# A change to a kernel

A Trainium2 kernel in raw Bass. Each change is traced through the code before it is run; then its result is given, and at the end why.

## The inputs

From the reference program:

~~~python
D_MODEL = 2048
BATCH = 1
SEQ = 256
DEPTH = 1
GRID_W = 64
CTX_LEN = 256
EPS = 1e-6
RWKV_HEADS = 16
RWKV_HEAD = 64
RWKV_DIM = RWKV_HEADS * RWKV_HEAD
DECAY_LORA = 96
AAA_LORA = 96
GATE_LORA = 256
N_DIR = 2
DECAY_SCALE = math.exp(-0.5)
LNX_EPS = 64e-5
MLA_HEADS = 16
Q_LORA = 512
KV_LORA = 512
QK_NOPE = 128
QK_ROPE = 64
V_HEAD = 128
ROPE_THETA = 10000.0
ATTN_SCALE = (QK_NOPE + QK_ROPE) ** -0.5
Q_BLOCK = 128
D_FF = 5632
CONV_W = 3
N_BRANCH = 2
RWKV_IN = 3 * RWKV_DIM + N_DIR * DECAY_LORA + N_DIR * AAA_LORA + GATE_LORA
MLA_IN = Q_LORA + KV_LORA + QK_ROPE
GATE_IN = N_BRANCH * D_MODEL
D_IN = RWKV_IN + MLA_IN + GATE_IN
RWKV_SPLITS = [RWKV_DIM, 2 * RWKV_DIM, 3 * RWKV_DIM,
               3 * RWKV_DIM + N_DIR * DECAY_LORA,
               3 * RWKV_DIM + N_DIR * (DECAY_LORA + AAA_LORA)]
DEPTH_2 = 2
D_MIX = D_MODEL
SSD_WIDTH = D_MIX // 2
SSD_HEAD_DIM = 64
SSD_HEADS = SSD_WIDTH // SSD_HEAD_DIM
SSD_GROUPS = 2
SSD_STATE = 128
SSD_CONV = 4
def setup_inputs(seed=0):
    out = dict(first_inputs(seed))
    for name, value in second_inputs(seed + 1).items():
        if name != "x":
            out[name + "_2"] = value
    return out
def setup_inputs(seed=0):
    import zlib
    import numpy as np
    out = dict(_drawn_inputs(seed))
    spreads = {}
    factors = {'norm_mix_pre': 4.386,
     'norm_mix_post': 7.419,
     'norm_ffn_pre': 6.316,
     'norm_ffn_post': 8.0,
     'rwkv_k_k': 6.653,
     'rwkv_k_a': 5.606,
     'rwkv_lnx_w': 8.0,
     'rwkv_lnx_b': 7.663,
     'mla_q_norm': 8.0,
     'mla_kv_norm': 8.0,
     'gate_b': 8.0,
     'ffn_conv_b': 8.0,
     'norm_w_2': 3.899,
     'ssd_conv_b_2': 4.838,
     'ssd_norm_w_2': 6.78,
     'cfm_conv_b_2': 8.0,
     'cfm_ln_w_2': 8.0,
     'cfm_ln_b_2': 8.0,
     'att_q_norm_w_2': 8.0,
     'att_k_norm_w_2': 8.0,
     'att_lambda_q1_2': 8.0,
     'att_lambda_k1_2': 8.0,
     'att_lambda_q2_2': 5.026,
     'att_lambda_k2_2': 3.764,
     'att_subln_w_2': 8.0,
     'ssd_d_2': 64.0}
    for name, (base, spread) in spreads.items():
        noise = np.random.default_rng([zlib.crc32(name.encode()), seed]).standard_normal(out[name].shape)
        drawn = base * np.exp(spread * noise) if base else spread * noise
        out[name] = __import__('jax').numpy.asarray(drawn.astype(out[name].dtype))
    for name, factor in factors.items():
        out[name] = (out[name] * factor).astype(out[name].dtype)
    return out
~~~

## The kernel

This version passes the check below. Parts that the changes do not touch are left out, as marked.

~~~python
import math
from contextlib import ExitStack, contextmanager
import numpy as np
import concourse.bass as bass
from concourse import mybir
F32 = mybir.dt.float32
ACT = mybir.ActivationFunctionType
ALU = mybir.AluOpType
AX = mybir.AxisListType.X
P = 128
T = 256
D = 2048
# ... lines 13 to 118 left out
    at, out = 0, {}
# ... lines 120 to 124 left out
COL2, N_COL2 = _places(COLS_2)
def _pack_columns(a):
    pad = lambda v: np.concatenate([v, np.zeros((v.shape[0], P - v.shape[1]), np.float32)], 1).reshape(-1)
    mu = a['rwkv_mu'][0]
    o = 3 * R_DIM
    wb = a['ffn_conv_w'][0]
    parts = {
        'w0': a['rwkv_w0'][0], 'a0': a['rwkv_a0'][0], 'k_k': a['rwkv_k_k'][0], 'k_a': a['rwkv_k_a'][0],
        'r_k': a['rwkv_r_k'][0], 'lnx_w': a['rwkv_lnx_w'][0], 'lnx_b': a['rwkv_lnx_b'][0],
        'mu_r': mu[:R_DIM], 'mu_kv': mu[R_DIM:o], 'mu_wa': pad(mu[o:o + 4 * DLORA].reshape(4, DLORA)),
        'mu_g': mu[o + 4 * DLORA:], 'b_ada': a['b_ada'][0], 'mix_pre': a['norm_mix_pre'][0],
        'mix_post': a['norm_mix_post'][0], 'ffn_pre': a['norm_ffn_pre'][0], 'ffn_post': a['norm_ffn_post'][0],
        'q_norm': a['mla_q_norm'][0], 'kv_norm': a['mla_kv_norm'][0], 'gate_b': a['gate_b'][0],
        'conv_w': wb, 'conv_b': a['ffn_conv_b'][0]}
    return np.concatenate([_columns(np.asarray(parts[n]).reshape(-1)) for n, _ in COLS], 1)
def _pack_columns_2(a, l):
    twice = lambda v: np.concatenate([v, v])
    rep = lambda v: np.repeat(v, 64)
    wide = lambda v: np.broadcast_to(v[None, :], (P, v.shape[0]))
    lam = np.zeros((P, 4), np.float32)
    for n, k in enumerate(('att_lambda_q1_2', 'att_lambda_k1_2', 'att_lambda_q2_2', 'att_lambda_k2_2')):
        lam[:64, n] = a[k][l]
    parts = {
        'norm': a['norm_w_2'][l], 's_conv_w': a['ssd_conv_w_2'][l], 's_conv_b': a['ssd_conv_b_2'][l],
        's_norm': a['ssd_norm_w_2'][l], 'c_conv_w': a['cfm_conv_w_2'][l], 'c_conv_b': a['cfm_conv_b_2'][l],
        'ln_w': a['cfm_ln_w_2'][l], 'ln_b': a['cfm_ln_b_2'][l], 'qn_w': twice(a['att_q_norm_w_2'][l]),
        'kn_w': twice(a['att_k_norm_w_2'][l]), 'subln': a['att_subln_w_2'][l], 's_d': rep(a['ssd_d_2'][l])}
    cols = []
    for n, _ in COLS_2:
        if n == 'lam':
            cols.append(lam)
        elif n == 'dt_b':
            cols.append(wide(a['ssd_dt_bias_2'][l]))
        elif n == 'a_log':
            cols.append(wide(a['ssd_a_log_2'][l]))
# ... lines 160 to 166 stand in the diff
def _constants():
    i = np.arange(P)
    c = {}
    c['ident'] = np.eye(P)
    c['ones'] = np.ones((P, P))
    c['halves'] = (i[:, None] // 64 == i[None, :] // 64).astype(float)
    def rot(half):
        m = np.zeros((P, P))
        for j in range(P):
            if j % (2 * half) < half:
                m[j + half, j] = -1
# ... lines 178 to 184 stand in the diff
    pos = np.where(j[:, None] < 32, (t // 64)[None, :], (t % 64)[None, :]).astype(np.float32)
    ang = pos * f[j % 16][:, None]
# ... lines 187 to 193 stand in the diff
    c['causal'] = np.stack([fwd, bwd], 1)
    to_mid = np.stack([i <= 63, i >= 63], 1).astype(float)
    j = np.arange(P + 1)[None, :]
    c['sums'] = np.stack([i[:, None] < j, i[:, None] >= j], 1) - to_mid[:, :, None]
    head = lambda n: 2 * n + i // 64
    c['heads'] = np.stack([head(n)[:, None] == np.arange(16)[None, :] for n in range(8)], 1)
    c['fold'] = i[:, None] % 32 == np.arange(2)[None, :]
    future = np.where(i[:, None] >= i[None, :], 0.0, -1e30)
    c['future3'] = np.concatenate([future, np.zeros((P, P)), future], 1)
    return np.concatenate([np.asarray(c[n], np.float32).reshape(P, -1) for n, _ in CONSTS], 1)
class Line:
    def __init__(self, sem):
        self.sem, self.count, self.turn = sem, {}, {}
    def _value(self, key):
        n = self.count.get(key, 0)
        if key in self.turn:
            i, per = self.turn[key]
            return i * per + n
        return n
    def up(self, eng, by=1):
        key = ('inc', id(eng))
        self.count[key] = self.count.get(key, 0) + by
        return by
    def now(self, eng):
        return self._value(('inc', id(eng)))
    def due(self, eng, by=1):
        key = ('wait', id(eng))
        self.count[key] = self.count.get(key, 0) + by
        return self._value(key)
@contextmanager
def turns(eng, n, per):
    with eng.Fori(0, n) as i:
        before = {}
        for line, k in per.items():
            for role in ('inc', 'wait'):
# ... lines 229 to 238 left out
def build_program(nc, A, out):
    ctx = ExitStack()
    with ctx:
# ... lines 242 to 247 left out
        small = ctx.enter_context(nc.sbuf_tensor("small", [P, 64], F32))
# ... lines 249 to 327 left out
        class Banks:
            def __init__(self, name, make=line):
                self.full = [make(f"{name}_full{h}") for h in range(2)]
                self.free = [make(f"{name}_free{h}") for h in range(2)]
            def per(self, k=1):
                return {x: k for x in self.full + self.free}
        def column_block(pe, b, half, ktiles, moving, subs=((0, 128), (128, 128), (256, 128), (384, 128)), extra=None,
                         before=(), last_bank=None):
# ... lines 336 to 365 left out
        def rms(X, chunks, width, feats, sq, rstd, bank=0):
# ... lines 367 to 373 left out
            def pe(p):
                for c in range(chunks):
                    if c % step == 0:
                        p.wait_ge(squared.sem, squared.due(p))
                    mm = M.matmul(ps[:, bank, 0:width], C('ones'), sq[:, c], start=(c == 0), stop=(c == chunks - 1))
# ... lines 379 to 403 left out
        csil = small[:, 0:32].rearrange("p (k s) -> p k s", s=2)
        xin = [view(TMP + 4096, DC, T), view(TMP, DC, T)]
        craw = small[:, 32:64]
# ... lines 407 to 431 left out
        win = Banks("win")
        both = lambda kc: hh[:, :, kc, :]
        lat = lambda kc: hL[:, kc, :]
        def front_pe(p):
# ... lines 436 to 447 left out
            def fold(g):
                p.wait_ge(con_in.sem, 32)
                p.wait_ge(row_ready.sem, g + 1)
                for n in range(4):
                    mm = M.matmul(ps[:, 7, 2 * n:2 * n + 2], rows[:, g % 2, n * P:(n + 1) * P], C('fold'),
# ... lines 453 to 471 left out
            def norm_sum(q):
                p.wait_ge(con_in.sem, 32)
                p.wait_ge(sq_sum.sem, 2 - q)
                for c in range(4):
                    mm = M.matmul(ps[:, 5 + q, 0:T], C('ones'), xsq[q][:, c], start=(c == 0), stop=(c == 3))
                mm.then_inc(norm_mm.sem, 1)
            def block(g, left):
# ... lines 479 to 487 left out
                fold(g)
# ... lines 489 to 500 left out
        def front_act(a):
            a.wait_ge(c_in.sem, 16)
            S.activation(small[:, 0:32], craw, ACT.Sigmoid).then_inc(c_sig.sem, c_sig.up(a))
# ... lines 504 to 527 left out
        def front_dve(v):
# ... lines 529 to 532 left out
            V.tensor_tensor(small[:, 0:32], small[:, 0:32], craw, ALU.mult).then_inc(dve_step.sem, dve_step.up(v))
# ... lines 534 to 646 left out
        def late_rows(p):
            p.wait_ge(late_summed.sem, late_summed.due(p, 4 * LATE))
            for b in range(LATE // 4):
                q = 32 * (b % 4)
                mm = M.matmul(ps[q:q + 32, 4 + b // 4, :], C('ones')[:, 0:32], part[:, b], start=True, stop=True,
                              tile_position=(0, q))
            mm.then_inc(late_row_mm.sem, 1)
        def late_columns(p):
            p.wait_ge(late_row_in.sem, 2)
            for g in range(4):
                for s in range(4):
                    mm = M.matmul(ps[:, 4, (4 * g + s) * 4:(4 * g + s) * 4 + 4], late_row[:, g, s * P:(s + 1) * P],
                                  C('ident')[:, 0:P:32], start=True, stop=True)
# ... lines 660 to 679 left out
        def win_pe(p):
            def key_sums():
                p.wait_ge(cq_in.sem, 1)
                rms_k[0](p)
                M.matmul(ps[:, 2, 0:T], C('rot_mla'), kpe[:, T:2 * T], start=True, stop=True)\
# ... lines 685 to 729 left out
        def win_dve(v):
# ... lines 731 to 760 left out
            V.tensor_tensor(kr, ps[:, 2, 0:T], C('sin_mla'), ALU.mult).then_inc(dve_step.sem, dve_step.up(v))
            V.tensor_tensor(kpe[:, T:2 * T], kpe[:, T:2 * T], C('cos_mla'), ALU.mult)\
# ... lines 763 to 786 left out
        UNITS = ("qr", "qn0", "qn1", "kn0", "kn1", "rot", "kn2", "kn3", "v0", "v1", "v2", "v3")
        BY_DVE = ("qr", "kn0", "rot", "kn2", "v1")
        BY_ACT = ("qn0", "qn1", "kn1", "kn3", "v0", "v2", "v3")
        BETWEEN = (("qr", "qn0", "qn1"), ("kn0", "kn1", "rot"), ("kn2", "kn3", "v0"), ("v1", "v2", "v3"))
# ... lines 791 to 803 left out
        def mla_pe(p):
            slot_of = {}
            def unit(g, u):
# ... lines 807 to 812 left out
                if u == "rot":
                    wait_unit_in(p, g, "qr")
                    for c in range(2):
                        mm = M.matmul(ps[:, bank, c * T:(c + 1) * T], C('rot_mla'), qraw[:, c], start=True, stop=True)
# ... lines 817 to 845 left out
            def scores(g, h):
                e, b, b0 = 64 * (h % 2), g % 2, score_banks(g, h)
                wait_unit_in(p, g, "rot" if h < 2 else "kn2")
# ... lines 849 to 864 left out
            def turn_over(g, h):
# ... lines 866 to 869 left out
                for qt in range(2):
                    for kt in range(4):
                        mm = M.transpose(ps[:, 2 + qt, kt * P:(kt + 1) * P], pr[:, h % 2, qt, kt * P:(kt + 1) * P],
                                         C('ident'))
# ... lines 874 to 955 left out
        def mla_dve(v):
            def unit_move(g, u):
# ... lines 958 to 960 left out
                if u == "qr":
                    V.tensor_copy(qraw[:], pair).then_inc(unit_dve.sem, 1)
                    wait_unit_in(v, g, u)
                    V.tensor_tensor(qr[:, b], qraw[:], over(C('cos_mla'), 2, T), ALU.mult)\
                        .then_inc(dve_step.sem, dve_step.up(v))
                elif u == "rot":
                    v.wait_ge(dve_step.sem, dve_step.now(v))
                    V.tensor_tensor(qraw[:], pair, over(C('sin_mla'), 2, T), ALU.mult)\
# ... lines 969 to 1058 left out
        one_less = small[:, 0:RC]
# ... lines 1060 to 1195 left out
        def rw_pe(p):
            vtok = lambda n, x, h: kv[:, RC + n % 2 * HF + h % 4,
                                      n // 4 * T + x * P + h // 4 * 64:n // 4 * T + x * P + h // 4 * 64 + 64]
            def values():
                p.wait_ge(rw_zero.sem, 3)
                for g in range(8):
# ... lines 1202 to 1204 left out
                    for c in range(2):
                        for t in range(2):
                            at = g // 4 * T + t * P
                            mm = M.transpose(ps[:, bank, (2 * c + t) * P:(2 * c + t + 1) * P],
                                             kv[:, RC + g % 4 * 2 + c, at:at + P], C('ident'))
# ... lines 1210 to 1260 left out
            def turn_over(n):
                p.wait_ge(ev['p_in'], 2 * n + 2)
                p.wait_ge(ev['kt_ready'], n + 1)
                for k, src in enumerate((BT, KT)):
# ... lines 1265 to 1270 left out
                    for x in range(2):
                        for c in range(HF):
                            mm = M.transpose(ps[:, 6 - 2 * k + x, c * P:(c + 1) * P],
                                             src[:, n % 2, c, x * P:x * P + P], C('ident'))
# ... lines 1275 to 1820 left out
        bm = Banks("merge")
# ... lines 1822 to 1842 left out
                unit_tiles.setdefault(n, []).append((slot, filled[slot].count['wait', id(p)]))
# ... lines 1844 to 1924 left out
        def merge_pe(p):
            def by_head(src, mmline):
                for n in range(4):
                    mm = M.matmul(ps[:, n, :], C('halves'), src[:, 2 * n:2 * n + 2].rearrange("p c t -> p (c t)"),
# ... lines 1929 to 1977 left out
        def merge_act(a):
# ... lines 1979 to 2005 left out
            def first_products(half):
                full[half] += 1
                a.wait_ge(bm.full[half].sem, full[half])
                S.copy(first_of[:, half], banks_of(half)[:, :, 0, 0]).then_inc(first_in.sem, 1)
            for b in range(EARLY_BLOCKS):
                first_products(GATE_HALF[b])
# ... lines 2012 to 2015 left out
            for half in OUT_HALF + RWKV_HALF:
                first_products(half)
# ... lines 2018 to 2086 left out
        def again(name):
            return Line(spent_left.pop())
# ... lines 2089 to 2104 left out
        warm = small[:, 48:50]
        x_back = line("x_back")
        nb = {n: again(f"norm_{n}") for n in ("coefs xs sq acc sum var root h2 x_new hb hx ff_acc").split()}
        bw, bf = Banks("out", again), Banks("ffn", again)
        def wait(eng, name, n=1):
# ... lines 2110 to 2114 left out
        def out_pe(p, ktiles, moving, before, second=None, squares=4):
# ... lines 2116 to 2120 left out
            for c in range(4):
                M.matmul(ps[:, 0, 0:T], C('ones'), sq4[:, 0, c], start=(c == 0), stop=False)
            wait(p, "sq", squares)
            for c in range(4):
                mm = M.matmul(ps[:, 0, 0:T], C('ones'), sq4[:, 3, c], start=False, stop=(c == 3))
# ... lines 2126 to 2206 left out
        conv_ready, gelu_ready, gv_in = again("ff_conv"), again("ff_gelu"), again("gv_in")
# ... lines 2208 to 2211 left out
        h2_scaled, h2_in, t_in4 = again("h2_scaled"), again("h2_in"), again("t_in4")
        s_in, p1_in = again("s_in"), again("p1_in")
# ... lines 2214 to 2235 left out
        def ffn_pe(p):
# ... lines 2237 to 2240 left out
            for c in range(4):
                mm = M.matmul(ps[:, 7, 0:T], C('ones'), sq4[:, 0, c], start=(c == 0), stop=(c == 3))
# ... lines 2243 to 2258 left out
        t_down, s_down, batch_mm, op1_in, quarters_in, d_p1, d_sq, d_scaled, d_acc = (again(f"down_{n}") for n in (
# ... lines 2260 to 2266 left out
        def down_pe(p):
# ... lines 2268 to 2306 left out
            for c in range(2):
                M.matmul(ps[:, 6, 0:T], C('ones'), dsq[:, 0, c], start=(c == 0), stop=False)
            p.wait_ge(d_sq.sem, DOWN_PAIRS)
            for c in range(2):
                mm = M.matmul(ps[:, 6, 0:T], C('ones'), dsq[:, 1, c], start=False, stop=(c == 1))
# ... lines 2312 to 2504 left out
        qk = pj[:, 20:28]
# ... lines 2506 to 2513 left out
        sqa = view(31232, 8, T)
# ... lines 2515 to 2522 left out
        N = {n: again(f"b2_{n}") for n in (
            "dt_mm z_in lnd dt_in a_in v_mm xs_mm cb_mm "
            "conv silu glu_s glu taps taps_pool ea "
            "bc_mm diff dec dmul y_mm y_out v_in xs_in").split()}
        hX = view(16384, DC, T)
        def norm2_pe(p):
            wait(p, "acc")
            for c in range(4):
                mm = M.matmul(ps[:, 4, 0:T], C('ones'), sq4[:, 0, c], start=(c == 0), stop=(c == 3))
            mm.then_inc(nb["sum"].sem, nb["sum"].up(p))
        def norm2_act(a, l):
            if l == 0:
                a.sem_inc(mb.free[0].sem, mb.free[0].up(a))
                a.sem_inc(mb.free[1].sem, mb.free[1].up(a))
            for g in range(4):
                wait(a, "x_new")
                for c in range(4 * g, 4 * g + 4):
                    ins = S.activation(hX[:, c], xT[:, c], ACT.Copy, scale=K2(l, 'norm', c))
                ins.then_inc(nb["hx"].sem, nb["hx"].up(a))
                S.activation(sq4[:, g], xT[:, 4 * g:4 * g + 4], ACT.Square).then_inc(nb["sq"].sem, nb["sq"].up(a))
            wait(a, "var")
            S.activation(rsx, rsx, ACT.Sqrt).then_inc(nb["root"].sem, nb["root"].up(a))
        def square_sums(v, *groups):
            for g in groups:
                V.tensor_tensor(sq4[:, 0], sq4[:, 0], sq4[:, g], ALU.add).then_inc(dve_step.sem, dve_step.up(v))
                v.wait_ge(dve_step.sem, dve_step.now(v))
        def norm2_dve(v, l):
            if l == 0:
                wait(v, "sq", 3)
                square_sums(v, 1, 2)
            wait(v, "sq")
            square_sums(v, 3)
            v.sem_inc(nb["acc"].sem, nb["acc"].up(v))
            variance(v, rsx, ps[:, 4, 0:T])
            for g in range(4):
                V.tensor_tensor(hB[:, 4 * g:4 * g + 4], hX[:, 4 * g:4 * g + 4], over(rsx, 4, T), ALU.mult)\
                    .then_inc(nb["hb"].sem, nb["hb"].up(v))
# ... lines 2560 to 2566 stand in the diff
        m_full, m_quarters, m_sums, m_p1, m_rows, m_small = (again(f"mix7_{n}") for n in (
            "full quarters sums p1 rows small").split())
        M_T = [view(at, HD, P) for at in (26624, 27648, 28928, 29952)]
        M_S = [[view(at + 1024 * i, HD, P) for i in range(4)] for at in (36096,)] +\
            [[view(at, HD, P) for at in (40192, 41216, 42240, 25600)]]
        m_first = view(30976, 2, P)
        pair_tiles = {}
        def pair_half(k):
            return (k + 1) % 2 if k < 2 else k % 2
        def mix_pair(p, l, k):
            h, at_tile = pair_half(k), []
            def tile():
                slot = take_tile(p)
                at_tile.append((slot, filled[slot].count['wait', id(p)]))
                return quadrants(slot)
            def product(o, w, x):
                for n in range(HD):
                    mm = M.matmul(o, w[:, n], x(n), start=(n == 0), stop=(n == HD - 1))
                    if n == 0:
                        first = mm
                return first, mm
            X, Y = ps[:, 4 * h], ps[:, 4 * h + 1]
            S1, S2, S3, S4 = M_S[h]
            T1, T2, T3, T4 = M_T
            A11, A12 = tile()
            product(X[:, 0:P], A11, lambda n: hB[:, n, 0:P])[0].then_inc(slot_left.sem, slot_left.up(p))
            product(X[:, P:2 * P], A12, lambda n: hB[:, HD + n, 0:P])
            A21, A22 = tile()
            if k == 0:
                p.wait_ge(m_rows.sem, l + 1)
            product(Y[:, 3 * P:4 * P], A22, lambda n: T4[:, n])
            p.wait_ge(m_sums.sem, MPAIRS * l + k + 1)
            product(Y[:, 0:P], S1, lambda n: T1[:, n])[0].then_inc(slot_left.sem, slot_left.up(p))
            product(Y[:, P:2 * P], S3, lambda n: T3[:, n])
            product(X[:, 2 * P:3 * P], S2, lambda n: T2[:, n])
# ... lines 2602 to 2648 left out
            V.tensor_scalar(dd[:, h % 2, 0:T], ps[:, (h + 2) % 4, 0:T], acs[:, 0, h:h + 1], 0.0, ALU.subtract, ALU.min)\
                .then_inc(dve_step.sem, dve_step.up(v))
            V.tensor_scalar(dd[:, h % 2, T:T + P], ps[:, (h + 2) % 4, P:T], acs[:, 1, h:h + 1], 0.0, ALU.subtract, ALU.min)\
                .then_inc(N['diff'].sem, N['diff'].up(v))
            v.wait_ge(dve_step.sem, dve_step.now(v))
            v.wait_ge(N['diff'].sem, N['diff'].now(v))
        def mix_pe(p, l):
            block = lambda n, extra=None: column_block(p, mb, n % 2, 4, lambda kc: hB[:, kc, :], extra=extra)
            second = lambda bank: ps[:, bank, T:2 * T]
            def cumulative():
                p.wait_ge(N['z_in'].sem, N['z_in'].due(p))
                p.wait_ge(N['a_in'].sem, N['a_in'].due(p))
                o = second(4)
                M.matmul(o[:, 0:16], C('upto', 2, T)[:, 0, 0:P], av[:, 0], start=True, stop=True)
                M.matmul(o[:, 16:32], C('upto', 2, T)[:, 0, P:T], av[:, 0], start=True, stop=False)
                M.matmul(o[:, 16:32], C('upto', 2, T)[:, 1, P:T], av[:, 1], start=False, stop=True)
                p.wait_ge(at['lam_in'].sem, at['lam_in'].due(p))
                M.matmul(second(5)[:, 0:2], C('ones'), lamv[:, 0:2], start=True, stop=True)
            def sums(bank, src):
                for c in range(4):
                    M.matmul(ps[:, bank, 0:T], C('ones'), src[:, c], start=(c == 0), stop=(c == 3))
            def mean():
                p.wait_ge(N['taps'].sem, N['taps'].due(p))
                p.wait_ge(N['taps_pool'].sem, N['taps_pool'].due(p))
                sums(2, cc)
            def variance():
                p.wait_ge(lx['sq'].sem, lx['sq'].due(p))
                sums(6, csq)
            def chunkwise(bank, matrix, src, ready):
                p.wait_ge(ready.sem, ready.due(p))
                for c in range(4):
                    M.matmul(ps[:, bank + c // 2, c % 2 * T:(c % 2 + 1) * T], C(matrix), src[:, c], start=True, stop=True)
            def seven(n, extra):
                base, k = MPAIRS * l, 2 * MIX_SEVEN.index(n)
                if n == 6:
# ... lines 2684 to 2690 stand in the diff
                        p.wait_ge(m_quarters.sem, base + i - 1)
                    mix_pair(p, l, i)
            hx = lambda: wait(p, "hx")
            def hx_sum():
                norm2_pe(p)
                hx()
            column_block(p, mb, 0, 4, lambda kc: hX[:, kc, :],
                         before=([hx, hx, hx_sum, hx], [lambda: wait(p, "hx", 3), hx_sum, lambda: None, lambda: None])[l])
            wait(p, "hb", 4)
            for tau in range(2):
                for k in range(DC):
                    mm = M.matmul(ps[:, 7, tau * S_HEADS:(tau + 1) * S_HEADS], hB[:, k, tau * P:(tau + 1) * P],
                                  dtw[:, l, k, :], start=(k == 0), stop=(k == DC - 1))
            mm.then_inc(N['dt_mm'].sem, N['dt_mm'].up(p))
            p.wait_ge(mb.free[1].sem, drained_by(l, 1))
            mix_pair(p, l, 0)
            p.wait_ge(mb.free[0].sem, drained_by(l, 0))
            mix_pair(p, l, 1)
            p.wait_ge(m_quarters.sem, MPAIRS * l + 2)
            block(2)
            p.wait_ge(N['dt_in'].sem, N['dt_in'].due(p))
            block(3, cumulative)
            block(4)
            block(5)
            seven(6, mean)
# ... lines 2716 to 2724 stand in the diff
            mm.then_inc(N['v_mm'].sem, N['v_mm'].up(p))
            p.wait_ge(N['silu'].sem, N['silu'].due(p, 12))
            def xs(tau, bank):
                for c in range(8):
                    mm = M.transpose(ps[:, bank + c // 4, (c % 4) * P:(c % 4 + 1) * P],
                                     xc[:, c, tau * P:(tau + 1) * P], C('ident'))
                mm.then_inc(N['xs_mm'].sem, N['xs_mm'].up(p))
# ... lines 2732 to 2738 stand in the diff
            mm.then_inc(N['cb_mm'].sem, N['cb_mm'].up(p))
            p.wait_ge(N['v_in'].sem, N['v_in'].due(p))
            scan_sums(p, 0)
            scan_sums(p, 1)
            xs(1, 6)
        def mix_act(a, l):
            def drain_block(half, dst, extra=()):
                a.wait_ge(mb.full[half].sem, mb.full[half].due(a))
                for func, to, src in extra:
                    S.activation(to, src, func).then_inc(act_step.sem, act_step.up(a))
                S.copy(dst, ps[:, 4 * half:4 * half + 4, 0:T]).then_inc(act_step.sem, act_step.up(a))
                a.wait_ge(act_step.sem, act_step.now(a))
                a.sem_inc(mb.free[half].sem, mb.free[half].up(a))
            def chunk4(n):
                return pj[:, 4 * n:4 * n + 4]
            def first_products(*ks):
                for k in ks:
                    a.wait_ge(m_full.sem, MPAIRS * l + k + 1)
                    S.copy(m_first[:, pair_half(k)], ps[:, 4 * pair_half(k), 0:P]).then_inc(m_p1.sem, 1)
            def small_in(dst, bank):
                src = ps[:, bank, 0:T] if len(dst.shape) == 2 else\
                    ps[:, bank:bank + 2, :].rearrange("p b (c t) -> p b c t", c=2)
                to = dst if len(dst.shape) == 2 else dst.rearrange("p (b c) t -> p b c t", c=2)
# ... lines 2762 to 2767 stand in the diff
            def silu(n, chunks):
                S.activation(pj[:, n:n + chunks], pj[:, n:n + chunks], ACT.Silu).then_inc(act_step.sem, act_step.up(a))
                a.wait_ge(act_step.sem, act_step.now(a))
            mb.full[0].due(a)
            a.wait_ge(N['z_in'].sem, N['z_in'].due(a))
            S.activation(adt[:], adt[:], ACT.Exp, scale=-1.0).then_inc(act_step.sem, act_step.up(a))
            a.wait_ge(act_step.sem, act_step.now(a))
            S.activation(ea, K2(l, 'a_log', 0, 16), ACT.Exp).then_inc(N['ea'].sem, N['ea'].up(a))
            S.activation(adt[:], adt[:], ACT.Ln, bias=1.0).then_inc(N['lnd'].sem, N['lnd'].up(a))
            first_products(0, 1)
            a.wait_ge(m_quarters.sem, MPAIRS * l + 2)
            S.activation(pj[:, 4:8], pj[:, 4:8], ACT.Sigmoid).then_inc(N['glu_s'].sem, N['glu_s'].up(a))
            for n in range(2, 6):
                drain_block(n % 2, chunk4(n), [(ACT.Copy, acs[:], ps[:, 4, T:T + 32].rearrange("p (a b) -> p a b", a=2)),
                                               (ACT.Exp, lamv[:, 2:4], ps[:, 5, T:T + 2])] if n == 3 else ())
            S.activation(sqa[:, 0:4], qk[:, 0:4], ACT.Square).then_inc(at['sq'].sem, at['sq'].up(a))
            for c in XORD:
                a.wait_ge(N['conv'].sem, N['conv'].due(a))
                S.activation(xc[:, c], xc[:, c], ACT.Silu, bias=K2(l, 's_conv_b', c))\
                    .then_inc(N['silu'].sem, N['silu'].up(a))
            first_products(2)
            small_in(mean_c, 2)
            first_products(3)
            projected(6)
            S.activation(sqa[:, 4:8], qk[:, 4:8], ACT.Square).then_inc(at['sq'].sem, at['sq'].up(a))
            a.wait_ge(lx['centred'].sem, lx['centred'].due(a))
            S.activation(csq[:], cx[:], ACT.Square).then_inc(lx['sq'].sem, lx['sq'].up(a))
# ... lines 2795 to 2804 stand in the diff
            projected(9)
            silu(32, 8)
            a.wait_ge(lx['norm'].sem, lx['norm'].due(a))
            for c in range(4):
# ... lines 2809 to 2822 stand in the diff
            silu(44, 4)
        def cfm_taps(eng, step, E, l, chunks):
            for c in chunks:
                E.tensor_scalar(cc[:, c], cu[:, c], K2(l, 'c_conv_w', 4 * (CFM_K - 1) + c),
                                               K2(l, 'c_conv_b', c), ALU.mult, ALU.add)\
                    .then_inc(step.sem, step.up(eng))
                eng.wait_ge(step.sem, step.now(eng))
            for j in range(1, CFM_K):
                for c in chunks:
                    if E is G:
                        E.tensor_scalar(ctap[:, j:T], cu[:, c, 0:T - j],
                                                       K2(l, 'c_conv_w', 4 * (CFM_K - 1 - j) + c), None, ALU.mult)\
                            .then_inc(step.sem, step.up(eng))
                        eng.wait_ge(step.sem, step.now(eng))
                        E.tensor_tensor(cc[:, c, j:T], cc[:, c, j:T], ctap[:, j:T], ALU.add)\
                            .then_inc(step.sem, step.up(eng))
                        eng.wait_ge(step.sem, step.now(eng))
                        continue
                    E.scalar_tensor_tensor(cc[:, c, j:T], cu[:, c, 0:T - j],
                                                          K2(l, 'c_conv_w', 4 * (CFM_K - 1 - j) + c), cc[:, c, j:T],
                                                          ALU.mult, ALU.add)\
                        .then_inc(step.sem, step.up(eng))
                    eng.wait_ge(step.sem, step.now(eng))
        def mix_pool(g, l):
            g.wait_ge(N['glu_s'].sem, N['glu_s'].due(g))
            G.tensor_tensor(cu[:], pj[:, 0:4], pj[:, 4:8], ALU.mult).then_inc(N['glu'].sem, N['glu'].up(g))
            g.wait_ge(N['glu'].sem, N['glu'].now(g))
            cfm_taps(g, pool_step, G, l, POOL_CHUNKS)
            g.sem_inc(N['taps_pool'].sem, N['taps_pool'].up(g))
        def mix_dve(v, l):
            lam4 = K2(l, 'lam', 0, 4).rearrange("p (a b) -> p a b", b=2)
            V.tensor_tensor(lamv[:, 0:2].unsqueeze(2), lam4[:, :, 0:1], lam4[:, :, 1:2], ALU.mult)\
                .then_inc(at['lam_in'].sem, at['lam_in'].up(v))
            v.wait_ge(at['lam_in'].sem, at['lam_in'].now(v))
            mix_rows(v, l)
            mix_sums(v, l, 0)
            v.wait_ge(mb.full[0].sem, 3 * l + 1)
            V.tensor_tensor(pj[:, 0:4], ps[:, 0:4, 0:T], over(rsx, 4, T), ALU.mult).then_inc(dve_step.sem, dve_step.up(v))
            v.wait_ge(dve_step.sem, dve_step.now(v))
            v.sem_inc(mb.free[0].sem, mb.free[0].up(v))
            v.wait_ge(N['dt_mm'].sem, N['dt_mm'].due(v))
            bias = over(K2(l, 'dt_b', 0, 16), 2, S_HEADS)
            V.tensor_tensor(zdt[:], ps[:, 7, 0:32].rearrange("p (a b) -> p a b", a=2), bias, ALU.add)\
                .then_inc(N['dt_in'].sem, N['dt_in'].up(v))
            v.wait_ge(N['dt_in'].sem, N['dt_in'].now(v))
            V.tensor_scalar(adt[:], zdt[:], -1.0, None, ALU.mult).then_inc(dve_step.sem, dve_step.up(v))
            v.wait_ge(dve_step.sem, dve_step.now(v))
            V.tensor_tensor(adt[:], adt[:], zdt[:], ALU.max).then_inc(dve_step.sem, dve_step.up(v))
            v.wait_ge(dve_step.sem, dve_step.now(v))
            v.sem_inc(N['z_in'].sem, N['z_in'].up(v))
            mix_sums(v, l, 1)
            v.wait_ge(N['lnd'].sem, N['lnd'].due(v))
            v.wait_ge(N['ea'].sem, N['ea'].due(v))
            V.scalar_tensor_tensor(dtv[:], zdt[:], 0.0, adt[:], ALU.max, ALU.add)\
                .then_inc(dve_step.sem, dve_step.up(v))
            v.wait_ge(dve_step.sem, dve_step.now(v))
            V.scalar_tensor_tensor(av[:], dtv[:], -1.0, over(ea, 2, S_HEADS), ALU.mult, ALU.mult)\
                .then_inc(N['a_in'].sem, N['a_in'].up(v))
            v.wait_ge(N['a_in'].sem, N['a_in'].now(v))
            mix_quarters(v, l, 0)
            mix_quarters(v, l, 1)
            v.wait_ge(N['glu'].sem, N['glu'].due(v))
            cfm_taps(v, dve_step, V, l, [c for c in range(4) if c not in POOL_CHUNKS])
            v.sem_inc(N['taps'].sem, N['taps'].up(v))
            for n, c in enumerate(XORD):
                if n % 4 == 0:
                    block = 2 + n // 4
                    v.wait_ge(mb.free[block % 2].sem, drained_by(l, block))
                src, dst = pj[:, 8 + n], xc[:, c]
                V.tensor_scalar(dst, src, K2(l, 's_conv_w', 36 + c), None, ALU.mult)\
                    .then_inc(dve_step.sem, dve_step.up(v))
                v.wait_ge(dve_step.sem, dve_step.now(v))
                for j in range(1, 4):
                    ins = V.scalar_tensor_tensor(dst[:, j:T], src[:, 0:T - j], K2(l, 's_conv_w', 12 * (3 - j) + c),
                                                 dst[:, j:T], ALU.mult, ALU.add)
                    ready = N['conv'] if j == 3 else dve_step
# ... lines 2899 to 2905 stand in the diff
                    .then_inc(lx['centred'].sem, lx['centred'].up(v))
                v.wait_ge(lx['centred'].sem, lx['centred'].now(v))
            def normed(half):
                x, m = qk[:, 4 * half:4 * half + 4], sqa[:, 4 * half:4 * half + 4]
                small(7 + half)
                V.tensor_scalar(m, m, 1.0 / 64, EPS, ALU.mult, ALU.add).then_inc(at['ms_in'].sem, at['ms_in'].up(v))
                v.wait_ge(at['ms_in'].sem, at['ms_in'].now(v))
                v.wait_ge(at['root'].sem, at['root'].due(v))
                V.reciprocal(m, m).then_inc(dve_step.sem, dve_step.up(v))
                v.wait_ge(dve_step.sem, dve_step.now(v))
                V.scalar_tensor_tensor(x, x, K2(l, ('kn_w', 'qn_w')[half]), m, ALU.mult, ALU.mult)\
                    .then_inc(at['normed'].sem, at['normed'].up(v))
                v.wait_ge(at['normed'].sem, at['normed'].now(v))
            def layer_normed():
                small(9)
                V.tensor_scalar(rs_c, rs_c, 1.0 / 512, EPS, ALU.mult, ALU.add)\
                    .then_inc(lx['var_in'].sem, lx['var_in'].up(v))
                v.wait_ge(lx['var_in'].sem, lx['var_in'].now(v))
                v.wait_ge(lx['root'].sem, lx['root'].due(v))
                V.reciprocal(rs_c, rs_c).then_inc(dve_step.sem, dve_step.up(v))
                v.wait_ge(dve_step.sem, dve_step.now(v))
                V.tensor_tensor(cx[:], cx[:], over(rs_c, 4, T), ALU.mult).then_inc(lx['norm'].sem, lx['norm'].up(v))
# ... lines 2928 to 2934 stand in the diff
                V.tensor_tensor(x, x, m, ALU.add).then_inc(dve_step.sem, dve_step.up(v))
                v.wait_ge(dve_step.sem, dve_step.now(v))
            mix_sums(v, l, 2)
            mix_sums(v, l, 3)
            work = {2: centred, 4: lambda: normed(0), 6: lambda: normed(1), 8: layer_normed,
                    10: lambda: turned(0), 12: lambda: turned(1)}
            for k in range(2, MPAIRS):
                mix_quarters(v, l, k)
                if k + 2 < MPAIRS:
                    mix_sums(v, l, k + 2)
                if k in work:
                    work[k]()
            def steps_times_x(tau, bank):
                v.wait_ge(N['xs_mm'].sem, N['xs_mm'].due(v))
                V.tensor_tensor(
                    xdt[:, tau].rearrange("p (b h) k -> p b h k", b=2),
                    ps[:, bank:bank + 2, :].rearrange("p b (h k) -> p b h k", h=8),
                    dtv[:, tau].rearrange("p (b h) -> p b h", b=2).unsqueeze(3).to_broadcast([P, 2, 8, 64]), ALU.mult)\
                    .then_inc(dve_step.sem, dve_step.up(v))
                v.wait_ge(dve_step.sem, dve_step.now(v))
            steps_times_x(0, 0)
            v.sem_inc(N['xs_in'].sem, N['xs_in'].up(v))
            v.wait_ge(N['cb_mm'].sem, N['cb_mm'].due(v))
            for g in range(2):
                V.tensor_tensor(cbm[:, g, 0:T], ps[:, 4 + g, 0:T], C('upto', 2, T)[:, 0], ALU.mult)\
                    .then_inc(dve_step.sem, dve_step.up(v))
                V.tensor_tensor(cbm[:, g, T:T + P], ps[:, 4 + g, T:T + P], C('upto', 2, T)[:, 1, P:T], ALU.mult)\
                    .then_inc(dve_step.sem, dve_step.up(v))
                v.wait_ge(dve_step.sem, dve_step.now(v))
            scan_diff(v, 0)
            scan_diff(v, 1)
            steps_times_x(1, 6)
        def ssd_pe(p):
            p.wait_ge(N['xs_in'].sem, N['xs_in'].due(p))
            def head(h):
# ... lines 2970 to 2982 left out
        y_read, piece_done, piece_in2 = again("y_read"), again("piece_done"), again("piece_in2")
# ... lines 2984 to 3026 left out
        bo = Banks("out2")
        y_part = again("y_part")
        out_moving = lambda kc: yv[:, kc, :]
        def att_pe(p, l):
            def scores(h):
                if h >= 2:
                    p.wait_ge(at['s_max'].sem, at['s_max'].due(p))
                for c in range(2):
                    e = 64 * c
                    b = 2 * (h % 2) + c
                    M.matmul(ps[:, b, 0:P], qk[e:e + 64, 4 + h, 0:P], qk[e:e + 64, h, 0:P], start=True, stop=True)
                    mm = M.matmul(ps[:, b, P:P + T], qk[e:e + 64, 4 + h, P:T], qk[e:e + 64, h, :], start=True, stop=True)
                mm.then_inc(at['s_mm'].sem, at['s_mm'].up(p))
            def values(h):
                p.wait_ge(at['w_in'].sem, at['w_in'].due(p))
                for n in range(3):
                    mm = M.transpose(ps[:, 4 + h % 2, n * P:(n + 1) * P], wt[:, h % 2, n * P:(n + 1) * P], C('ident'))
# ... lines 3044 to 3100 left out
            def head_norms():
                p.wait_ge(at['o_in'].sem, at['o_in'].due(p))
                p.wait_ge(at['osq'].sem, at['osq'].due(p))
                for n in range(2):
                    mm = M.matmul(ps[:, 4 + n, :], C('ones'), sqa[:, 2 * n:2 * n + 2].rearrange("p c t -> p (c t)"),
# ... lines 3106 to 3122 left out
        def att_act(a, l):
            def exps(h):
                a.wait_ge(at['s_max'].sem, at['s_max'].due(a))
                b = h % 2
                for c in range(2):
                    for qt, (lo, hi) in enumerate(((0, P), (P, P + T))):
                        n = 2 * c + qt
                        ins = S.activation(sa[:, b, c, lo:hi], sa[:, b, c, lo:hi], ACT.Exp,
                                           bias=small[:, 16 * b + 4 + n:16 * b + 5 + n], scale=1.0 / 8,
                                           accum_out=small[:, 16 * b + 8 + n:16 * b + 9 + n])
# ... lines 3133 to 3150 left out
            S.activation(sqa[:, 0:4], oa[:], ACT.Square).then_inc(at['osq'].sem, at['osq'].up(a))
            a.wait_ge(at['om_in'].sem, at['om_in'].due(a))
            S.activation(sqa[:, 0:4], sqa[:, 0:4], ACT.Sqrt).then_inc(at['oroot'].sem, at['oroot'].up(a))
        def att_dve(v, l):
# ... lines 3155 to 3164 left out
            def maxes(h):
                v.wait_ge(at['s_mm'].sem, at['s_mm'].due(v))
                b = h % 2
                m = small[:, 16 * b:16 * b + 4].rearrange("p (c q) -> p c q", c=2)
# ... lines 3169 to 3175 left out
                V.tensor_scalar(small[:, 16 * b + 4:16 * b + 8], small[:, 16 * b:16 * b + 4], -1.0 / 8,
# ... lines 3177 to 3179 left out
            def mix(h):
                v.wait_ge(at['s_exp'].sem, at['s_exp'].due(v))
                b = h % 2
                r = small[:, 16 * b + 12:16 * b + 16]
                V.reciprocal(r, small[:, 16 * b + 8:16 * b + 12]).then_inc(dve_step.sem, dve_step.up(v))
# ... lines 3185 to 3205 left out
            mix(0)
            mix(1)
# ... lines 3208 to 3218 left out
            mix(2)
            mix(3)
# ... lines 3221 to 3223 left out
            V.tensor_scalar(sqa[:, 0:4].rearrange("p (b c) t -> p b c t", b=2), all4(4, 2), 1.0 / P, EPS,
# ... lines 3225 to 3231 left out
            V.reciprocal(sqa[:, 0:4], sqa[:, 0:4]).then_inc(dve_step.sem, dve_step.up(v))
            v.wait_ge(dve_step.sem, dve_step.now(v))
            V.scalar_tensor_tensor(oa[:], oa[:], lamv[:, 5:6], sqa[:, 0:4], ALU.mult, ALU.mult)\
# ... lines 3235 to 3253 left out
        stored = again("stored")
# ... lines 3255 to 3354 left out
~~~

## The check

Each version is built for the chip and then run in the instruction-level simulator with its race detector on. The run must end, and the outputs must be finite and agree with the reference within bounds. A version can fail by a data race, a semaphore race, a deadlock, NaN or inf, wrong values, a read of memory that it has not written, or a refusal by the build. The simulator fills memory that was never written with NaN and refuses most reads of bytes that still belong to an earlier tile.

## Change 1, to the kernel above

~~~diff
--- before.py
+++ after.py
@@ -160,7 +160,7 @@
         else:
             cols.append(_columns(np.asarray(parts[n]).reshape(-1)))
     return np.concatenate(cols, 1)
-CONSTS = [('ident', P), ('ones', P), ('fold', 2), ('halves', P), ('rot_mla', P), ('rot_att', P), ('cos_mla', T), ('sin_mla', T),
+CONSTS = [('ident', P), ('ones', P), ('fold', 2), ('halves', P), ('rot_mla', P), ('cos_mla', T), ('sin_mla', T),
           ('cos_att', T), ('sin_att', T), ('upto', 2 * T), ('causal', 2 * 2 * P), ('sums', 2 * (P + 1)),
           ('heads', 8 * 16), ('future3', 3 * P)]
 CON, N_CON = _places(CONSTS)
@@ -178,7 +178,7 @@
             else:
                 m[j - half, j] = 1
         return m
-    c['rot_mla'], c['rot_att'] = rot(16), rot(32)
+    c['rot_mla'] = rot(16)
     t = np.arange(T)
     f = (np.float32(10000.0) ** (-np.arange(0, 32, 2, dtype=np.float32) / np.float32(32))).astype(np.float32)
     j = i % 64
@@ -187,7 +187,7 @@
     c['cos_mla'], c['sin_mla'] = np.cos(ang), np.sin(ang)
     f2 = (1.0 / (np.float32(10000.0) ** (np.arange(0, 64, 2, dtype=np.float32) / np.float32(64)))).astype(np.float32)
     ang = t[None, :].astype(np.float32) * f2[i % 32][:, None]
-    c['cos_att'], c['sin_att'] = np.cos(ang), np.sin(ang)
+    c['cos_att'], c['sin_att'] = np.cos(ang), np.sin(ang) * np.where(i[:, None] % 64 < 32, -1.0, 1.0)
     c['upto'] = np.stack([(i[:, None] + P * s <= t[None, :]).astype(float) for s in range(2)], 1)
     fwd = np.stack([i[:, None] < i[None, :], i[:, None] <= i[None, :]], 1)
     bwd = np.stack([i[:, None] > i[None, :], i[:, None] >= i[None, :]], 1)
@@ -2560,7 +2560,7 @@
         lx = {n: again(f"cfm_{n}") for n in ("centred", "sq", "var_in", "root", "norm", "silu")}
         at = {n: again(f"att_{n}") for n in (
             "sq ms_in root normed lam_in s_mm s_max s_exp w_in t_mm t_in o_mm o_in osq om_mm om_in oroot").split()}
-        mb = Banks("mix", again)
+        mb, swapped = Banks("mix", again), again("att_swapped")
         def drained_by(l, n):
             return 1 + (2 * l + (n - 1) // 2 if n % 2 else 3 * l + n // 2 + 1)
         MPAIRS = 2 * len(MIX_SEVEN)
@@ -2684,7 +2684,7 @@
                     p.wait_ge(mb.free[0].sem, drained_by(l, 4))
                     p.wait_ge(mb.free[1].sem, drained_by(l, 5))
                 if n > 7:
-                    p.wait_ge(m_small.sem, 6 * l + n - 7)
+                    p.wait_ge(m_small.sem, 4 * l + n - 7)
                 extra()
                 for i in (k, k + 1):
                     if n > 6:
@@ -2716,9 +2716,9 @@
             seven(7, lambda: chunkwise(6, 'halves', sqa[:, 0:4], at['sq']))
             seven(8, lambda: chunkwise(2, 'halves', sqa[:, 4:8], at['sq']))
             seven(9, variance)
-            seven(10, lambda: chunkwise(2, 'rot_att', qk[:, 0:4], at['normed']))
-            seven(11, lambda: chunkwise(6, 'rot_att', qk[:, 4:8], at['normed']))
-            p.wait_ge(m_small.sem, 6 * l + 5)
+            seven(10, lambda: None)
+            seven(11, lambda: None)
+            p.wait_ge(m_small.sem, 4 * l + 3)
             for tau in range(2):
                 for c in range(4):
                     mm = M.transpose(ps[:, 2 + tau, c * P:(c + 1) * P], pj[:, 28 + c, tau * P:(tau + 1) * P], C('ident'))
@@ -2732,7 +2732,7 @@
             p.wait_ge(m_quarters.sem, MPAIRS * l + 13)
             xs(0, 0)
             p.wait_ge(m_quarters.sem, MPAIRS * l + 14)
-            p.wait_ge(m_small.sem, 6 * l + 6)
+            p.wait_ge(m_small.sem, 4 * l + 4)
             for g in range(2):
                 M.matmul(ps[:, 4 + g, 0:T], xc[:, 8 + g, 0:P], xc[:, 10 + g], start=True, stop=True)
                 mm = M.matmul(ps[:, 4 + g, T:T + P], xc[:, 8 + g, P:T], xc[:, 10 + g, P:T], start=True, stop=True)
@@ -2762,6 +2762,11 @@
                 S.copy(to, src).then_inc(m_small.sem, 1)
             def projected(n):
                 a.wait_ge(m_quarters.sem, MPAIRS * l + 2 * MIX_SEVEN.index(n) + 2)
+            def half_swaps(half):
+                a.wait_ge(at['normed'].sem, at['normed'].due(a))
+                for o in range(0, P, 32):
+                    a.dma_start(sqa[o:o + 32, 4 * half:4 * half + 4], qk[o ^ 32:(o ^ 32) + 32, 4 * half:4 * half + 4])\
+                        .then_inc(swapped.sem, 16)
             def root(line_in, x, line_out):
                 a.wait_ge(line_in.sem, line_in.due(a))
                 S.activation(x, x, ACT.Sqrt).then_inc(line_out.sem, line_out.up(a))
@@ -2795,10 +2800,14 @@
             first_products(4)
             small_in(sqa[:, 0:4], 6)
             root(at['ms_in'], sqa[:, 0:4], at['root'])
-            first_products(5, 6)
+            first_products(5)
+            half_swaps(0)
+            first_products(6)
             small_in(sqa[:, 4:8], 2)
             root(at['ms_in'], sqa[:, 4:8], at['root'])
-            first_products(7, 8)
+            first_products(7)
+            half_swaps(1)
+            first_products(8)
             small_in(rs_c, 6)
             root(lx['var_in'], rs_c, lx['root'])
             first_products(9)
@@ -2809,14 +2818,10 @@
                 S.activation(cx[:, c], cx[:, c], ACT.Silu, scale=K2(l, 'ln_w', c), bias=K2(l, 'ln_b', c))\
                     .then_inc(act_step.sem, act_step.up(a))
                 a.wait_ge(act_step.sem, act_step.now(a))
-            first_products(10)
-            small_in(sqa[:, 0:4], 2)
-            first_products(11)
+            first_products(10, 11)
             projected(10)
             silu(40, 4)
-            first_products(12)
-            small_in(sqa[:, 4:8], 6)
-            first_products(13)
+            first_products(12, 13)
             a.wait_ge(N['v_mm'].sem, N['v_mm'].due(a))
             S.copy(vT[:], ps[:, 2:4, :]).then_inc(N['v_in'].sem, N['v_in'].up(a))
             projected(11)
@@ -2899,7 +2904,7 @@
                     ins.then_inc(ready.sem, ready.up(v))
                     v.wait_ge(ready.sem, ready.now(v))
             def small(n):
-                v.wait_ge(m_small.sem, 6 * l + n - 5)
+                v.wait_ge(m_small.sem, 4 * l + n - 5)
             def centred():
                 small(6)
                 V.scalar_tensor_tensor(cx[:], over(mean_c, 4, T), -1.0 / 512, cc[:], ALU.mult, ALU.add)\
@@ -2928,7 +2933,7 @@
                 v.wait_ge(lx['norm'].sem, lx['norm'].now(v))
             def turned(half):
                 x, m = qk[:, 4 * half:4 * half + 4], sqa[:, 4 * half:4 * half + 4]
-                small(10 + half)
+                v.wait_ge(swapped.sem, 64 * (2 * l + half + 1))
                 V.tensor_tensor(m, m, over(C('sin_att'), 4, T), ALU.mult).then_inc(dve_step.sem, dve_step.up(v))
                 V.tensor_tensor(x, x, over(C('cos_att'), 4, T), ALU.mult).then_inc(dve_step.sem, dve_step.up(v))
                 v.wait_ge(dve_step.sem, dve_step.now(v))
~~~

### Trace

1. The diff, in order.
- `CONSTS` and `_constants` drop `rot_att`; `sin_att` gains a sign by partition.
- `swapped = again("att_swapped")` is one added semaphore.
- `seven`, the V and `cb` waits and `small(n)` count `m_small` at 4 per layer instead of 6.
- `seven(10)` and `seven(11)` lose their rotation matmuls into banks 2-3 and 6-7.
- `half_swaps(half)` is new: four ACT-issued DMAs from `qk` to `sqa`, each adding 16 to `swapped`.
- `mix_act` places `half_swaps(0)` after `first_products(5)` and `half_swaps(1)` after `first_products(7)`. It drops two `small_in` calls.
- `turned(half)` waits for `swapped` at `64 * (2 * l + half + 1)` instead of `small(10 + half)`.

2. Does the swap equal the old product? `rot(32)` sets `m[j + 32, j] = -1` for j % 64 < 32 and `m[j - 32, j] = 1` otherwise. The product therefore gave -x[j+32] in a low half and x[j-32] in a high one. The DMAs use o = 0, 32, 64, 96 with sources o ^ 32 = 32, 0, 96, 64. These are unsigned swaps, and the new factor -1.0 for `i % 64 < 32` supplies the sign. The only printed use of `sin_att` is `turned`, so the values agree.

3. Are the DMA operands legal? Each side is 32 partitions by 4 chunks by 256 fp32. Partitions are taken from dim 0, and the offset stays inside the tensor. Source and destination have the same dtype and both lie in SBUF. The Trainium skill's DMA page makes a DMA issued from ACT an HWDGE one and gives no objection to a plain copy. Four DMAs cover all 128 partitions, so every byte of the half in `sqa` has a writer.

4. Does the `m_small` count still fit? The remaining `small_in` calls are `mean_c` (value 1), `sqa[:, 0:4]` (2), `sqa[:, 4:8]` (3) and `rs_c` (4). `small(6)` asks 4l+1 and `small(9)` asks 4l+4. `seven(8)` asks 4l+1, `seven(11)` asks 4l+4. The V transposes into banks 2 and 3 ask 4l+3, which follows the copy of `sqa[:, 4:8]` from bank 2. The `cb` matmuls ask 4l+4. For l = 1 the values 5 to 8 continue without a gap.

5. Can the new ACT wait deadlock? `half_swaps(0)` needs `normed(0)`, which DVE runs after `mix_quarters(4)` and `mix_sums(6)`. `small(7)` and the `root` that `normed(0)` awaits come on ACT after `first_products(4)`, before the swap. PE pair 6 needs `base + i - 1` = 5 quarters, that is quarters 0-4, already done by then. `half_swaps(1)` needs `normed(1)` at k = 6; its `small(8)` and root precede `first_products(7)`. The printed lines show no cycle; the bodies of `mix_quarters` and `mix_sums` are left out.

6. Do the DMAs read and overwrite safely? `normed(half)` reads `m` and writes `x` in the instruction that increments `at['normed']`. ACT's `due` is 1 for half 0, 2 for half 1, then 3 and 4 in layer 1. DMA issue follows that write. The reciprocal's use of `m` is the same instruction, so overwriting `sqa` is ordered too. This side closes on `a.wait_ge(at['normed'].sem, at['normed'].due(a))`.

7. What does the wait in `turned(0)` prove? In layer 0 it asks `swapped` >= 64. Half 0's four DMAs together add 4 * 16 = 64. Half 1's four add another 64 to the same semaphore. The question is whether half 1 can be issued before half 0 has landed or before `turned(0)` has passed.

8. On ACT the order is `half_swaps(0)`, `first_products(6)`, `small_in`, `root`, `first_products(7)`, `half_swaps(1)`. None of these waits on `swapped`. `half_swaps(1)` waits only for `normed(1)`, which DVE runs at k = 6, while `turned(0)` runs at k = 10. Thus DVE's first wait on `swapped` comes after it released half 1. Nothing printed requires `turned(0)` before `half_swaps(1)`; ACT may have issued all eight DMAs when DVE reaches the wait.

9. Does queue order close that? The Trainium skill's DMA page says completion is not FIFO per issuing engine. It warns that two in-flight DMAs sharing one semaphore can satisfy a wait early by partial increments. Each HWDGE copy also has the unused 16 - k share posted at once. The outermost size here is 32, so k can be 16 on the stated rule, but 16 engines still finish independently. For example, three DMAs of half 0 landed (48) plus one DMA of half 1 (16) give 64 with 32 partitions of half 0 still outstanding. The wait is met by different increments.

10. What follows in data? `V.tensor_tensor(m, m, over(C('sin_att'), 4, T), ALU.mult)` would read `sqa[:, 0:4]` while a DMA writes it, and the cosine product would write `qk[:, 0:4]` while a DMA reads it. The data race is a consequence of the ambiguous wait.

11. Other trips: `turned(1)` in layer 0 asks 128, the sum of all eight DMAs, so it is exact. Layer 1's DMAs follow layer 1's `normed`, which DVE reaches after that 128. There `turned(0)` asks 192 with half 1's 64 again possibly in flight, repeating the same ambiguity; 256 is exact.

12. Does the semaphore's reuse matter? `again` pops a spent one; the lines that clear it and the remaining stock are left out, so no finding rests there.

13. Weighing: arithmetic, banks, `m_small` and progress hold. The fault is the wait for 64 (and 192), which half 1's unordered increments can satisfy in place of half 0's. In time half 0 would usually land long before, so values alone would probably be right, but the detector judges the ordering. The forecast is a semaphore race on `swapped`, with the data race on `sqa` and `qk` behind it.

Verdict before the run: it fails with a semaphore race (chance of passing: 11 in 100).

### Result

The version failed with a semaphore race.

~~~text
SemaphoreRace: DVE (I-17809) waits for semaphore $172 rw_p_mm >= 64, which can be met by Activation (I-13280) (incremented it to 16), Activation (I-13281) (incremented it to 32), Activation (I-13282) (incremented it to 48), Activation (I-13283) (incremented it to 64) and also by Activation (I-13292) (incremented it to 80), Activation (I-13293) (incremented it to 96), Activation (I-13294) (incremented it to 112), Activation (I-13295) (incremented it to 128): on hardware the wait may pass after either.
~~~

## Trying a fix

Steps 8 and 9 found this: $172, shown as `rw_p_mm`, is reused as `swapped`. I-17809 is layer 0's `turned(0)` waiting for 64; I-13280 to I-13283 are half 0's DMAs, and I-13292 to I-13295 are half 1's. Half 1 must follow half 0's landing.

~~~diff
--- before.py
+++ after.py
@@ -2765,4 +2765,6 @@
             def half_swaps(half):
                 a.wait_ge(at['normed'].sem, at['normed'].due(a))
+                if half:
+                    a.wait_ge(swapped.sem, 64 * (2 * l + 1))
                 for o in range(0, P, 32):
                     a.dma_start(sqa[o:o + 32, 4 * half:4 * half + 4], qk[o ^ 32:(o ^ 32) + 32, 4 * half:4 * half + 4])\
~~~

ACT now issues half 1 only after `swapped` reaches 64, or 192 in layer 1, so its increments follow those that `turned(0)` counts. The added wait depends only on DMAs already issued, so it brings no cycle, and it takes no further semaphore. Layer 1's half 0 already follows layer 0's wait for 128. The remaining risk is a fault hidden in a left-out line, such as another use of the `sqa` bytes. Chance of passing: 88 in 100.

The patched version passed the check.

The run confirms that one ACT wait for 64, or 192 in layer 1, before half 1 satisfies the check; the patched version was not run on a chip. It cures the fault with more order than the data need: the halves touch disjoint bytes, yet can no longer be in flight together, and ACT's later work also waits behind half 0's landing. No other printed wait on `swapped` needs mending. The sentence before the patch that half 1 must follow half 0's landing is stricter than the rule: a semaphore of its own for half 1 would also keep the counts apart.

## Why change 1 failed

A wait for a count proves a group of DMAs landed only if any increment it did not count is ordered after the wait, or after the increments that it counted. The Trainium skill's DMA page gives the hardware side: completion is not FIFO per issuing engine. Before the change, `turned` waited on `m_small`, raised by 1 by each ACT copy, in program order on one engine. By the DMA page a chip could read `sqa[:, 0:4]` before its swap landed.

The trace in hindsight. The forecast was right, and steps 7 to 9 decided it; the message bears out the counts of steps 7 and 11 for layer 0. One sentence of step 6 is false: `V.reciprocal(m, m)` is not the instruction that increments `at['normed']` but an earlier one, and DVE's wait on `dve_step` orders it before that one; the step's conclusion stands. The example in step 9 is also false for k = 16: each engine takes its ring in order, and its increment lands only after its earlier writes, so a whole DMA of half 1 cannot be counted while one of half 0 is outstanding. The step's conclusion stands, because the engines are not ordered against each other: eight engines with five increments each and eight with three also make 64, with half 0's fourth DMA unfinished on the latter. Layer 1's wait for 192 (step 11) and the data race of step 10 are not named by the message. Steps 5 and 12 rested partly on left-out lines. The patched version keeps the order of step 5, adds one ACT wait that only DMAs already issued can hold up, and ran to its end. It also keeps the reused semaphore of step 12, whose first listed increment brought it to 16, so it stood at 0 before.

To carry over. When a change lets two groups of DMAs increment one semaphore, check whether the second group can be issued before the first group's count has been reached by its own DMAs or the wait for it has passed; issue order on one engine does not make that count mean the first group landed.
